# Reworked first gather, ranking order and gate transposes between the router and the first expert item

A Trainium2 kernel in raw Bass, reviewed for correctness before it was run.

## The reference

~~~python
import math
import jax
import jax.numpy as jnp
from jax import lax
import numpy as np
D_MODEL = 1024
BATCH = 1
SEQ = 256
DEPTH = 1
D_MIX = D_MODEL
CONV_WIDTH = D_MIX // 2
CONV_GROUPS = 8
CONV_K = 3
GLA_WIDTH = D_MIX - CONV_WIDTH
GLA_HEADS = 4
GLA_DV = GLA_WIDTH // GLA_HEADS
GLA_DK = GLA_DV // 2
GLA_RANK = 16
GLA_NORMALIZER = 16.0
GLA_CHUNK = 64
N_EXPERTS = 32
TOP_K = 4
D_FF = D_MODEL
SWIGLU_LIMIT = 7.0
SWIGLU_ALPHA = 1.702
MOE_BLOCK = 256
RMS_EPS = 1e-5
D_IN = 3 * CONV_WIDTH + 2 * GLA_HEADS * GLA_DK + 2 * GLA_WIDTH + GLA_RANK
kernel_name = "hybrid_conv_gla_moe_block"
def rmsnorm(x, g):
    xf = x.astype(jnp.float32)
    y = xf * lax.rsqrt(jnp.mean(xf * xf, axis=-1, keepdims=True) + RMS_EPS)
    return (y * g.astype(jnp.float32)).astype(x.dtype)
def gla_chunked(q, k, v, log_a):
    bsz, nh, s, dk = q.shape
    dv = v.shape[-1]
    n = s // GLA_CHUNK
    q = q.reshape(bsz, nh, n, GLA_CHUNK, dk)
    k = k.reshape(bsz, nh, n, GLA_CHUNK, dk)
    v = v.reshape(bsz, nh, n, GLA_CHUNK, dv)
    b = jnp.cumsum(log_a.reshape(bsz, nh, n, GLA_CHUNK, dk), axis=3)
    b_last = b[..., -1:, :]
    q_dec = q * jnp.exp(b)
    k_dec = k * jnp.exp(-b)
    mask = jnp.tril(jnp.ones((GLA_CHUNK, GLA_CHUNK), dtype=bool))
    scores = jnp.where(mask, jnp.einsum('bhncd,bhnjd->bhncj', q_dec, k_dec), 0.0)
    o_intra = jnp.einsum('bhncj,bhnjv->bhncv', scores, v)
    kv = jnp.einsum('bhncd,bhncv->bhndv', k * jnp.exp(b_last - b), v)
    decay = jnp.exp(b_last[..., 0, :])
    def step(state, inp):
        dec, kv_n = inp
        return dec[..., None] * state + kv_n, state
    init = jnp.zeros((bsz, nh, dk, dv), q.dtype)
    _, s_before = lax.scan(step, init, (jnp.moveaxis(decay, 2, 0), jnp.moveaxis(kv, 2, 0)))
    s_before = jnp.moveaxis(s_before, 0, 2)
    o_inter = jnp.einsum('bhncd,bhndv->bhncv', q_dec, s_before)
    return (o_intra + o_inter).reshape(bsz, nh, s, dv)
def hybrid_mixer(h, w_in, conv_w, w_gk_up, b_gk_up, gla_norm_g, w_out):
    bsz, s, _ = h.shape
    sizes = [CONV_WIDTH, CONV_WIDTH, CONV_WIDTH, GLA_HEADS * GLA_DK, GLA_HEADS * GLA_DK,
             GLA_WIDTH, GLA_WIDTH, GLA_RANK]
    splits = [int(v) for v in np.cumsum(sizes)[:-1]]
    proj = h @ w_in
    u_h, gate_b, gate_c, q, k, v, g_out, gk_low = jnp.split(proj, splits, axis=-1)
    u = gate_c * u_h
    u_pad = jnp.pad(u, ((0, 0), (CONV_K - 1, 0), (0, 0)))
    conv = conv_w[0] * u_pad[:, 0:s]
    for i in range(1, CONV_K):
        conv = conv + conv_w[i] * u_pad[:, i:i + s]
    y_conv = gate_b * conv
    gk = gk_low @ w_gk_up + b_gk_up
    log_a = jax.nn.log_sigmoid(gk.astype(jnp.float32)) / GLA_NORMALIZER
    def heads(t, d):
        return t.astype(jnp.float32).reshape(bsz, s, GLA_HEADS, d).transpose(0, 2, 1, 3)
    o = gla_chunked(heads(q, GLA_DK) * (GLA_DK ** -0.5), heads(k, GLA_DK),
                    heads(v, GLA_DV), heads(log_a, GLA_DK))
    o = rmsnorm(o, gla_norm_g)
    o = o.transpose(0, 2, 1, 3).reshape(bsz, s, GLA_WIDTH).astype(h.dtype)
    y_gla = o * jax.nn.silu(g_out)
    return jnp.concatenate([y_conv, y_gla], axis=-1) @ w_out
def moe(h, w_router, b_router, w_gate_up, b_gate_up, w_down, b_down):
    bsz, s, d = h.shape
    t = bsz * s
    xf = h.reshape(t, d)
    logits = (xf @ w_router + b_router).astype(jnp.float32)
    top_v, top_i = lax.top_k(logits, TOP_K)
    gates = jax.nn.softmax(top_v, axis=-1).astype(h.dtype)
    tk = t * TOP_K
    e_flat = top_i.reshape(tk).astype(jnp.int32)
    tok_flat = jnp.repeat(jnp.arange(t, dtype=jnp.int32), TOP_K)
    gate_flat = gates.reshape(tk)
    counts = jnp.zeros((N_EXPERTS,), jnp.int32).at[e_flat].add(1)
    padded = ((counts + MOE_BLOCK - 1) // MOE_BLOCK) * MOE_BLOCK
    pad_end = jnp.cumsum(padded)
    pad_start = pad_end - padded
    grp_start = jnp.cumsum(counts) - counts
    order = jnp.argsort(e_flat, stable=True)
    e_sorted = e_flat[order]
    dest = pad_start[e_sorted] + (jnp.arange(tk, dtype=jnp.int32) - grp_start[e_sorted])
    n_rows = (-(-tk // MOE_BLOCK)) * MOE_BLOCK + N_EXPERTS * MOE_BLOCK
    n_blocks = n_rows // MOE_BLOCK
    row_tok = jnp.full((n_rows,), t, jnp.int32).at[dest].set(tok_flat[order])
    row_gate = jnp.zeros((n_rows,), h.dtype).at[dest].set(gate_flat[order])
    block_expert = jnp.minimum(
        jnp.searchsorted(pad_end, jnp.arange(n_blocks, dtype=jnp.int32) * MOE_BLOCK, side='right'),
        N_EXPERTS - 1).astype(jnp.int32)
    x_pad = jnp.concatenate([xf, jnp.zeros((1, d), xf.dtype)], axis=0)
    x_blocks = x_pad[row_tok].reshape(n_blocks, MOE_BLOCK, d)
    def expert_block(args):
        xb, eid = args
        gu = xb @ w_gate_up[eid] + b_gate_up[eid]
        gate = jnp.minimum(gu[:, :D_FF], SWIGLU_LIMIT)
        up = jnp.clip(gu[:, D_FF:], -SWIGLU_LIMIT, SWIGLU_LIMIT)
        glu = gate * jax.nn.sigmoid(gate * SWIGLU_ALPHA)
        return ((up + 1.0) * glu) @ w_down[eid] + b_down[eid]
    out = lax.map(expert_block, (x_blocks, block_expert)).reshape(n_rows, d)
    y = jnp.zeros((t + 1, d), h.dtype).at[row_tok].add(out * row_gate[:, None])[:t]
    return y.reshape(bsz, s, d)
def setup_inputs(seed: int = 0) -> dict:
    key = jax.random.key(seed)
    ks = jax.random.split(key, 17)
    f32 = jnp.float32
    def nrm(k, shape, scale):
        return jax.random.normal(k, shape, f32) * scale
    return {
        "x": nrm(ks[0], (BATCH, SEQ, D_MODEL), 1.0),
        "norm_mix_g": 1.0 + nrm(ks[1], (DEPTH, D_MODEL), 0.02),
        "w_in": nrm(ks[2], (DEPTH, D_MODEL, D_IN), D_MODEL ** -0.5),
        "conv_w": nrm(ks[3], (DEPTH, CONV_K, CONV_WIDTH), CONV_K ** -0.5),
        "w_gk_up": nrm(ks[4], (DEPTH, GLA_RANK, GLA_HEADS * GLA_DK), GLA_RANK ** -0.5),
        "b_gk_up": nrm(ks[5], (DEPTH, GLA_HEADS * GLA_DK), 0.1),
        "gla_norm_g": 1.0 + nrm(ks[6], (DEPTH, GLA_DV), 0.02),
        "w_out": nrm(ks[7], (DEPTH, D_MIX, D_MODEL), D_MIX ** -0.5),
        "norm_ffn_g": 1.0 + nrm(ks[8], (DEPTH, D_MODEL), 0.02),
        "w_router": nrm(ks[9], (DEPTH, D_MODEL, N_EXPERTS), D_MODEL ** -0.5),
        "b_router": nrm(ks[10], (DEPTH, N_EXPERTS), 0.01),
        "w_gate_up": nrm(ks[11], (DEPTH, N_EXPERTS, D_MODEL, 2 * D_FF), D_MODEL ** -0.5),
        "b_gate_up": nrm(ks[12], (DEPTH, N_EXPERTS, 2 * D_FF), 0.02),
        "w_down": nrm(ks[13], (DEPTH, N_EXPERTS, D_FF, D_MODEL), D_FF ** -0.5),
        "b_down": nrm(ks[14], (DEPTH, N_EXPERTS, D_MODEL), 0.02),
        "norm_final_g": 1.0 + nrm(ks[15], (D_MODEL,), 0.02),
    }
def reference(x, norm_mix_g, w_in, conv_w, w_gk_up, b_gk_up, gla_norm_g, w_out,
              norm_ffn_g, w_router, b_router, w_gate_up, b_gate_up, w_down, b_down,
              norm_final_g):
    for l in range(DEPTH):
        h = rmsnorm(x, norm_mix_g[l])
        x = x + hybrid_mixer(h, w_in[l], conv_w[l], w_gk_up[l], b_gk_up[l],
                             gla_norm_g[l], w_out[l])
        h = rmsnorm(x, norm_ffn_g[l])
        x = x + moe(h, w_router[l], b_router[l], w_gate_up[l], b_gate_up[l],
                    w_down[l], b_down[l])
    return rmsnorm(x, norm_final_g)
_drawn_inputs = setup_inputs
def setup_inputs(seed=0):
    import zlib
    import numpy as np
    out = dict(_drawn_inputs(seed))
    spreads = {}
    factors = {'gla_norm_g': 3.248,
     'b_router': 2.917,
     'b_gate_up': 6.225,
     'b_down': 7.204,
     'norm_final_g': 2.868}
    for name, (base, spread) in spreads.items():
        noise = np.random.default_rng([zlib.crc32(name.encode()), seed]).standard_normal(out[name].shape)
        drawn = base * np.exp(spread * noise) if base else spread * noise
        out[name] = jnp.asarray(drawn.astype(out[name].dtype))
    for name, factor in factors.items():
        out[name] = (out[name] * factor).astype(out[name].dtype)
    return out
~~~

## The kernel before

This version passed the check below.

Parts that the change does not touch are left out, as marked.

~~~python
import numpy as np
import concourse.bass as bass
from concourse import mybir
from contextlib import ExitStack
P = 128
D = 1024
T = 256
TT = T // P
KT = D // P
CONV = 512
CT = CONV // P
TAPS = 3
HEADS = 4
DK = 64
DV = 128
PAIRS = HEADS // 2
CH = 64
NCH = T // CH
RANK = 16
QUAD = 32
NORMALIZER = 16.0
E = 32
TOP = 4
F = 1024
LIMIT = 7.0
ALPHA = 1.702
EPS = 1e-5
SLOTS = 64
BLOCKS = T // SLOTS
EXTRA = T * TOP // SLOTS
TABLE = E + 2 * EXTRA
SPLITS = P // E
assert SPLITS == 4
COL_BGK, COL_GLA, COL_CONV, COL_FFN = 0, 2, 3, 3 + TAPS * CT
NCOLS = COL_FFN + KT
FIRST_KS = ((0, 1), (1, 2), (2, 4), (4, KT))
GPAD = 64
CHUNK = 4096
SLOT_BYTES = 4 * CHUNK
RING = 12
BIG = 3.0e38
MIX_CHUNKS = 8
MIX_SLOTS = 6
QK, VV, GG, UU, CC, BB, WO = range(7)
BLOCKED = (GG, UU, CC, BB)
PRODUCTS, SUMS, PARTS, QUADS = 7, 4, 4, 4
FIRST, SECOND = PRODUCTS * len(BLOCKED), PRODUCTS * (len(BLOCKED) + 1)
ITEM_CHUNKS = 6
HALF = 512
FREE = 11
ORDER = (FREE, 2, 3, 4, 5, 6, 7, 8, 9, 0, 1, 10)
IN_PARTS = {10: 2, 12: 4, 13: 2, 14: 2, 15: 2, 16: 2, 17: 2}
QUARTER = 256
BY_K = CHUNK // KT
HALVES = (0, 4 * BY_K, 8 * BY_K)
PIECES = {(E - 1, 3): HALVES, (E - 2, 4): HALVES, (E - 2, 5): HALVES,
          (E - 1, 4): (0, 2 * BY_K, 4 * BY_K, 8 * BY_K), (E - 1, 5): (0, 2 * BY_K, 6 * BY_K, 8 * BY_K)}
LAST = (E - 1) * ITEM_CHUNKS
SPARE = [ORDER[(LAST + ITEM_CHUNKS + j) % RING] for j in range(RING - ITEM_CHUNKS)]
DMA_SCRATCH = 1024
LOW = DMA_SCRATCH + 544
KEPT = 31168
# ... lines 63 to 69 left out
LOAD_ORDER = load_order()
PLACE_IN_ORDER = {item_chunk: g for g, item_chunk in enumerate(LOAD_ORDER)}
def place_in_order(it, j):
    return PLACE_IN_ORDER[it, j] if isinstance(it, int) else LAST + j
LOOP_FROM, LOOP_TO = 6, E - 4
PAIRED = range(LOOP_FROM, LOOP_TO)
COUNT_AT, FILL_AT, SUMS_AT, ROWS_AT = 4, 5, 4, (4, 5)
# ... lines 77 to 98 left out
LOADS = loads_by_chunk()
# ... lines 100 to 109 left out
def build(nc, x, x_cols, cols_in, w_qk, w_in, w_gk_down, w_gk_up, w_out, w_router, b_router, w_expert, b_gate_up, w_down_last, b_down, norm_final_g, out):
# ... lines 111 to 113 left out
    ALU = mybir.AluOpType
    ACT = mybir.ActivationFunctionType
    AX = mybir.AxisListType
# ... lines 117 to 120 left out
    with ctx:
        def sem(name):
            return ctx.enter_context(nc.semaphore(name))
# ... lines 124 to 200 left out
        slot1x = at("slot1x", [P, BLOCKS, P], slot_at(SPARE[0]) + 12288)
        act_last = at("act_last", [P, F // P, SLOTS], slot_at(SPARE[0]) + 14336)
        x_t_last = at("x_t_last", [P, KT, SLOTS], slot_at(SPARE[1]))
        p_t_last = at("p_t_last", [P, T], slot_at(SPARE[1]) + 2048)
        def act_of(it):
# ... lines 206 to 210 left out
        bank = [ctx.enter_context(nc.psum_tensor(f"bank{i}", [P, 512], f32)) for i in range(4)]
        y2 = [ctx.enter_context(nc.psum_tensor(f"y{t}", [P, 2, HALF], f32)) for t in range(TT)]
# ... lines 213 to 284 left out
        s_le = sem("logits_exp")
        s_cho = sem("chosen_ready")
        s_rk = sem("ranked")
        s_cnt = sem("counted")
        s_more = sem("more_ready")
        s_pref = sem("prefix_ready")
        s_hot = sem("hot_ready")
        s_tab = sem("table_summed")
        s_items = sem("items_ready")
        s_table = sem("table_ready")
        s_gt = sem("gates_transposed")
        s_gtk = sem("gates_t_ready")
        s_p0 = sem("first_p_row_ready")
        s_p = sem("p_row_ready")
        s_xg = sem("x_gathered")
        s_xr_a = sem("first_x_row_half_ready")
        s_xT_a = sem("first_x_half_turned")
        s_xt_a = sem("first_x_t_half_ready")
        s_xr = sem("x_row_ready")
        s_xT = sem("x_turned")
        s_xt = sem("x_t_ready")
        s_pt = sem("p_transposed")
        s_ptk = sem("p_t_ready")
        s_guk = sem("gate_up_kept")
        s_gu = sem("gate_up_transposed")
        s_gur = sem("gate_up_biased")
        s_gl = sem("gate_limited")
        s_ul = sem("up_limited")
        s_um = sem("up_times_gate")
        s_sig = sem("sigmoid_ready")
        s_av = sem("activation_ready")
# ... lines 316 to 336 left out
        PROJ = [(QK, 0), (QK, 1), ("gk", 0), (VV, 0), (VV, 1)]
        TURN_BANK = ((0, 3), (5, 6))
# ... lines 339 to 343 left out
            return chunk_view(BLOCKED[c], KT)[:, 4 * half:4 * half + 4, 2 * P * m:2 * P * (m + 1)]
        def h_block(half, t):
            return h_t[:, 4 * half:4 * half + 4, t * P:(t + 1) * P]
        def out_block(n, m, half):
            k = slice(0, CT) if half else slice(CT, KT)
            return ring[mix_slot(WO + n)][:, :].rearrange("p (q k c) -> p q k c", q=2, k=KT)[:, m, k, :]
        def y_block(half, t):
            k = slice(0, CT) if half else slice(CT, KT)
            return y_t[:, k, t * P:(t + 1) * P]
        def quad_of(x, m, t):
            return x[:, 2 * m:2 * m + 2, t * P:(t + 1) * P]
        out_a, out_b, out_c, out_d = ([bank[i][:, 0:2 * P] for i in banks] for banks in ((5, 1), (6, 4), (7, 7), (4, 2)))
        acc_a, acc_b, acc_c, acc_d = (bank[i][:, 0:2 * P].rearrange("p (a t) -> p a t", a=2) for i in (1, 2, 3, 0))
        def weights(it, j):
            return ring[expert_slot(it, j)][:, :].rearrange("p (k a n) -> p k a n", k=4, a=2)
        block = ctx.enter_context(nc.Block())
        @block.sync
        def _(sp):
            for i, (k0, k1) in enumerate(FIRST_KS):
                c = slice(GPAD + k0 * T if i else 0, GPAD + k1 * T)
                src = x_cols[P * c.start:P * c.stop].rearrange("(p n) -> p n", p=P)
                sp.dma_start(g_h[:, c], src).then_inc(s_xc[i], 16)
            sp.dma_start(wgk[:, :, :], w_gk_down.rearrange("p (k r) -> p k r", k=KT)).then_inc(s_small, 16)
            sp.dma_start(wgu[:, :, :], w_gk_up.rearrange("r (a p) -> r a p", p=P)).then_inc(s_small, 16)
            for t in range(TT):
                sp.dma_start(xs[:, t, :], x_v[:, t, :]).then_inc(s_x[t], 16)
            for c in range(1, MIX_CHUNKS):
                if c == MIX_SLOTS:
                    sp.dma_start(ring[FREE][:, :], w_expert[0, 0][:, 0:CHUNK]).then_inc(s_slot[FREE], 16)
                if c >= MIX_SLOTS:
                    sp.wait_ge(s_pj, PROJ.index((c - MIX_SLOTS, 1)) + 1)
# ... lines 375 to 464 left out
            sp.wait_ge(s_fin, 1)
            sp.dma_start(out_v[:, 0, HALF:D], y_out[:, 0, HALF:D]).then_inc(s_out, 16)
            sp.wait_ge(s_fin1, 1)
            sp.dma_start(out_v[:, 0, 0:HALF], y_out[:, 0, 0:HALF]).then_inc(s_out, 16)
            sp.wait_ge(s_fin, 2)
            sp.wait_ge(s_fin1, 2)
            sp.dma_start(out_v[:, 1, 0:HALF], y_out[:, 1, 0:HALF]).then_inc(s_out, 16)
            sp.wait_ge(s_fin, 3)
            sp.wait_ge(s_fin1, 3)
            sp.dma_start(out_v[:, 1, HALF:D], y_out[:, 1, HALF:D]).then_inc(s_out, 16)
            sp.wait_ge(s_out, 16 * 4)
        @block.gpsimd
        def _(pool):
# ... lines 478 to 497 left out
            link(pool.iota(slot1[:, :], pattern=[[0, 2], [1, SLOTS]], base=1,
                           channel_multiplier=0, allow_small_or_imprecise_dtypes=True))
            link(pool.iota(block_c[:, :], pattern=[[SLOTS, BLOCKS - 1]], base=SLOTS,
                           channel_multiplier=0, allow_small_or_imprecise_dtypes=True))
            link(pool.iota(boff_c[:, :], pattern=[[P, BLOCKS - 1]], base=P,
# ... lines 503 to 514 left out
            pool.wait_ge(s_used, LAST + ITEM_CHUNKS - RING + 1)
            pool.iota(slot1x[:, :, :], pattern=[[SLOTS, BLOCKS], [0, 2], [1, SLOTS]], base=1,
                      channel_multiplier=0, allow_small_or_imprecise_dtypes=True).then_inc(s_slot1x, 1)
            link(pool.memset(minus_half[:, :], -0.5))
# ... lines 519 to 523 left out
        def _(act_e):
            act_e.preload_act_table_set("natural_log_exp_and_others")
            for i, (k0, k1) in enumerate(FIRST_KS):
                c = slice(k0 * HALF, k1 * HALF)
                src = w_qk[P * c.start:P * c.stop].rearrange("(p n) -> p n", p=P)
                act_e.dma_start(ring[mix_slot(QK)][:, c], src).then_inc(s_qk[i], 16)
            act_e.dma_start(cols[:, :], cols_in).then_inc(s_cols, 16)
            act_e.wait_ge(s_const, 1)
            def square_sum(t, junk):
                act_e.activation(junk, xs[:, t, :], ACT.Square, accum_out=ss[:, t:t + 1]).then_inc(s_ss, 1)
            roots = [0]
            def rsqrt(t, total, plus):
# ... lines 536 to 565 left out
            def keep_part(c, p, product, src):
                act_e.wait_ge(s_prod, PRODUCTS * c + product)
                act_e.copy(parts_of[:, p, :, :], src).then_inc(s_part, 1)
            def keep_parts(c):
                act_e.wait_ge(s_quad, QUADS * c)
# ... lines 571 to 593 left out
            def keep_x2(turned, t, k0, k1, src_bank):
                act_e.wait_ge(s_tr, turned)
                c0 = k0 % 4 * P
                act_e.copy(h2[:, t, k0:k1, :],
                           src_bank[:, c0:c0 + (k1 - k0) * P].rearrange("p (a t) -> p a t", t=P)).then_inc(s_trA, 1)
            squares_done = [TT]
            def square_part(i, t, c0, c1):
                act_e.wait_ge(s_ss, squares_done[0])
                act_e.activation(bank[0][:, 0:c1 - c0], xs[:, t, c0:c1], ACT.Square, accum_out=ss3[:, i:i + 1]).then_inc(s_ss, 1)
                squares_done[0] += 1
            keep_x2(1, 0, 0, 4, bank[0])
# ... lines 605 to 613 left out
            keep_x2(3, 0, 4, 8, bank[3])
            keep_x2(4, 1, 0, 4, bank[5])
            act_e.wait_ge(s_x2, 8)
            square_part(3, 1, 768, 1024)
            act_e.wait_ge(s_parts, 1)
            act_e.copy(parts_sb[:, :], bank[4][:, P:2 * P]).then_inc(s_partk, 1)
            keep_x2(5, 1, 6, 8, bank[6])
            act_e.wait_ge(s_x2, 9)
            square_part(4, 1, 512, 768)
            act_e.wait_ge(s_rest, 2)
            act_e.wait_ge(s_ss, TT + 5)
            rsqrt(1, ss3[:, 4:5], rest[:, 2:3])
            act_e.wait_ge(s_lgk, 1)
            act_e.activation(ex[:, :, :], ex[:, :, :], ACT.Exp).then_inc(s_le, 1)
            for f in range(2):
                act_e.wait_ge(s_xg, 1)
                act_e.copy(x_row[:, f * 256:(f + 1) * 256], bank[3][:, f * 256:(f + 1) * 256]).then_inc((s_xr_a, s_xr)[f], 1)
            act_e.preload_act_table_set("sigmoid_and_others")
            def keep_gathered(it):
                act_e.wait_ge(s_xg, it + 1)
                act_e.copy(x_row[:, :], bank[3][:, :]).then_inc(s_xr, 1)
            def keep_p_t(it):
                act_e.wait_ge(s_pt, it + 1)
                act_e.copy(p_t_of(it)[:, :], bank[3][:, 0:T]).then_inc(s_ptk, 1)
            def keep_gate_up(it, h):
                act_e.wait_ge(s_used, used_after(it, 2 * h + 1))
                act_e.copy(gu_sb[:, h, :], bank[h][:, :]).then_inc(s_guk, 1)
            def sigmoid(it, h):
                act_e.wait_ge(s_gl, it * 2 + (h + 1))
                act_e.activation(act_of(it)[:, 4 * h:4 * h + 4, :], gu_b[:, 0, :, :], ACT.Sigmoid, scale=ALPHA).then_inc(s_sig, 1)
            def keep_z(it):
                act_e.wait_ge(s_dn, it + 1)
                act_e.copy(z[:, :], bank[0][:, :]).then_inc(s_z, 1)
            def evacuate(it, following):
                keep_p_t(it)
# ... lines 649 to 671 left out
            def squares(h, t, done, junk):
                c = slice(h * QUARTER, (h + 1) * QUARTER)
                act_e.activation(junk, y2[t][:, :, c], ACT.Square,
                                 accum_out=ssh[:, h, t:t + 1]).then_inc(done, 1)
            def last_item():
                act_e.preload_act_table_set("natural_log_exp_and_others")
                act_e.wait_ge(s_dnl, 1)
                act_e.copy(z[:, 0:QUARTER], bank[1][:, 0:QUARTER]).then_inc(s_zl, 1)
                act_e.wait_ge(s_yl, 2)
                squares(0, 0, s_sq, gu_sb[:, 0, :])
                act_e.wait_ge(s_xg2, 1)
                squares(0, 1, s_sq, x_t[:, :, :])
                act_e.wait_ge(s_dn, E)
                act_e.copy(z[:, QUARTER:HALF], bank[0][:, 0:QUARTER]).then_inc(s_z, 1)
            for it in range(LOOP_FROM):
                evacuate(it, it + 1)
# ... lines 688 to 712 left out
            act_e.wait_ge(s_pow, 1)
            scale(0, 0, HALF)
            act_e.wait_ge(s_pow, 2)
            scale(1, 0, QUARTER)
            scale(1, HALF, HALF + QUARTER)
        @block.vector
        def _(dve):
# ... lines 720 to 750 left out
            def twice(row):
                return row[:, :].rearrange("p (a t) -> p a t", a=1).broadcast_to([P, 2, T])
            def keep_scaled(n):
                what, i = PROJ[n]
# ... lines 755 to 895 left out
            dve.tensor_tensor(wr_g[:, :, :], wr[:, :, :],
                              cols[:, COL_FFN:COL_FFN + KT].rearrange("p (k a) -> p k a", a=1).broadcast_to([P, KT, E]),
                              ALU.mult).then_inc(s_wr, 1)
            dve.tensor_reduce(ident4[:, :], ident[:, :].rearrange("p (c e) -> p e c", c=SPLITS), AX.X, ALU.add).then_inc(s_id4, 1)
            dve.wait_ge(s_slot[mix_slot(WO)], 16)
            for n, done in enumerate((s_wsum, s_wsum2)):
# ... lines 902 to 944 left out
            def add_product(n, m, t, src):
                c = slice(HALF * n + 2 * P * m, HALF * n + 2 * P * (m + 1))
                dve.tensor_tensor(xs[:, t, c], xs[:, t, c], src[n], ALU.add).then_inc((s_xo, s_x2)[n], 1)
            dve.wait_ge(s_prod, FIRST + 1)
            add_product(0, 0, 0, out_a)
# ... lines 950 to 1000 left out
            def rank_and_place(t):
                dve.wait_ge(s_rk, t + 1)
                link(dve.scalar_tensor_tensor(out=rank1[:, t, :], in0=bank[5][:, t * E:(t + 1) * E], scalar=1.0,
                                              in1=chosen[:, t, :], op0=ALU.add, op1=ALU.mult))
                dve.tensor_scalar(p_row[:, t, :], slot1[:, 0:SLOTS], rank1[:, t, 0:1], rstd[:, t:t + 1],
                                  ALU.is_equal, ALU.mult).then_inc(s_p0, 1)
            dve.memset(four[:, :, TOP:8], BIG)
# ... lines 1008 to 1033 left out
            rank_and_place(1)
            link(dve.tensor_tensor(ex[:, :, :], lg[:, :, :], lmax[:, :, 0:1].broadcast_to([P, TT, E]), ALU.subtract))
            dve.sem_inc(s_lgk, 1)
            dve.wait_ge(s_le, 1)
            link(dve.tensor_tensor(ex[:, :, :], ex[:, :, :], chosen[:, :, :], ALU.mult))
            link(dve.tensor_reduce(ngt[:, :], ex[:, :, :], AX.X, ALU.add))
            link(dve.reciprocal(ngt[:, :], ngt[:, :]))
            dve.tensor_tensor(gates[:, :, :], ex[:, :, :],
                              ngt[:, :].rearrange("p (t a) -> p t a", a=1).broadcast_to([P, TT, E]), ALU.mult).then_inc(s_gtk, 1)
            dve.wait_ge(s_gtk, 1)
            def place_rows(e, slots):
                for t in range(TT):
                    dve.tensor_scalar(p_row[:, t, :], slots, rank1[:, t, ds(e, 1)], rstd[:, t:t + 1],
                                      ALU.is_equal, ALU.mult)
            def place_gates(e, slots2):
                for t in range(TT):
                    ins = dve.tensor_scalar(p_gate[:, t, :], slots2, rank1[:, t, ds(e, 1)],
                                            gates[:, t, ds(e, 1)], ALU.is_equal, ALU.mult)
                ins.then_inc(s_p, 1)
            def keep_turned(it):
                dve.wait_ge(s_xT, it + 1)
                g = cols[:, COL_FFN:COL_FFN + KT].rearrange("p (a f s) -> p a f s", a=2, s=1)
                dve.tensor_tensor(x_t_of(it)[:, :, :].rearrange("p (a f) s -> p a f s", a=2),
                                  bank[3][:, :].rearrange("p (f a s) -> p a f s", f=4, a=2),
                                  g.broadcast_to([P, 2, 4, SLOTS]), ALU.mult).then_inc(s_xt, 1)
            dve.tensor_copy(gates4[:, :, :, :], gates[:, :, :].rearrange("p t (a e) -> p t a e", a=1)
                            .broadcast_to([P, TT, SPLITS, E])).then_inc(s_gtk, 1)
            for i in range(2):
                dve.wait_ge((s_xT_a, s_xT)[i], 1)
                f = slice(2 * i, 2 * i + 2)
                dve.tensor_tensor(x_t[:, :, :].rearrange("p (a f) s -> p a f s", a=2)[:, :, f, :],
                                  bank[(2, 4)[i]][:, 0:256].rearrange("p (f a s) -> p a f s", f=2, a=2),
                                  cols[:, COL_FFN:COL_FFN + KT].rearrange("p (a f s) -> p a f s", a=2, s=1)[:, :, f, :]
                                  .broadcast_to([P, 2, 2, SLOTS]), ALU.mult).then_inc((s_xt_a, s_xt)[i], 1)
            place_gates(0, slot1[:, :])
            dve.wait_ge(s_gt, 1)
            dve.tensor_copy(gates_t[:, :, :], bank[6][:, 0:T].rearrange("e (t p) -> e t p", t=TT)).then_inc(s_gtk, 1)
            dve.wait_ge(s_cnt, 1)
            link(dve.tensor_copy(cnt[:, :], bank[7][0:E, 256:257]))
            dve.tensor_scalar(more[:, :], block_c[:, :], cnt[:, 0:1], None, ALU.is_lt).then_inc(s_more, 1)
            dve.wait_ge(s_bias, 16)
            def place_extras():
                dve.wait_ge(s_pref, 1)
                link(dve.tensor_reduce(n_f[0:1, 0:1], bank[3][0:1, 64:64 + BLOCKS - 1], AX.X, ALU.add))
                dve.tensor_scalar(n_items[0:1, 0:1], n_f[0:1, 0:1], float(E), None, ALU.add).then_inc(s_items, 1)
                link(dve.tensor_copy(place[:, :], bank[3][0:E, 0:BLOCKS - 1]))
                tot = BLOCKS - 1
                for b in range(1, BLOCKS - 1):
                    for a in range(b):
                        link(dve.tensor_tensor(place[:, b:b + 1], place[:, b:b + 1], bank[3][0:E, tot + a:tot + a + 1], ALU.add))
# ... lines 1084 to 1093 left out
            def activate_half(it, e, h):
# ... lines 1095 to 1097 left out
                dve.tensor_tensor(gu_b[:, :, :, :],
                                  bank[2][:, :].rearrange("p (f a s) -> p a f s", a=2, f=4),
                                  bias_t[:, :, 4 * h:4 * h + 4, ds(e, 1)]
                                  .broadcast_to([P, 2, 4, SLOTS]), ALU.add).then_inc(s_gur, 1)
                dve.wait_ge(s_gur, it * 2 + (h + 1))
                dve.tensor_scalar(gu_b[:, 0, :, :], gu_b[:, 0, :, :], LIMIT, None, ALU.min).then_inc(s_gl, 1)
# ... lines 1104 to 1112 left out
            def place_next(it):
                dve.wait_ge(s_pt, it + 1)
                place_rows(it + 1, slot1[:, 0:SLOTS])
                place_gates(it + 1, slot1[:, :])
            def activate(it):
# ... lines 1118 to 1125 left out
            def activate_last_two():
                a, b = E - 2, E - 1
                place_next(a)
                for h in range(2):
                    dve.wait_ge(s_gb, h + 1)
                    dve.tensor_copy(g_bc[:, h * HALF:(h + 1) * HALF], bank[3][:, :]).then_inc(s_gbk, 1)
                activate_half(a, a, 0)
                keep_turned(b)
# ... lines 1134 to 1136 left out
            def times_g(h, t, done):
                def part(x):
                    return x.rearrange("p (a n) -> p a n", a=2)[:, :, h * QUARTER:(h + 1) * QUARTER]
                dve.tensor_tensor(part(y_out[:, t, :]), y2[t][:, :, h * QUARTER:(h + 1) * QUARTER], part(g_bc[:, :]),
                                  ALU.mult).then_inc(done, 1)
            for it in range(LOOP_FROM):
# ... lines 1143 to 1152 left out
            with dve.If(n > E):
                dve.wait_ge(s_slot1x, 1)
                with dve.Fori(E, n) as it:
# ... lines 1156 to 1158 left out
                    dve.wait_ge(s_pt, it)
                    place_rows(e, s1[:, ds(b, SLOTS)])
                    place_gates(e, s1[:, ds(b, P)])
                    keep_turned(it)
# ... lines 1163 to 1179 left out
            dve.wait_ge(s_pow, 1)
            dve.tensor_scalar(y_out[:, 0, HALF:D], y_out[:, 0, HALF:D], rstd[:, 0:1], None, ALU.mult).then_inc(s_fin, 1)
            dve.wait_ge(s_pow, 2)
            for nn in range(2):
                c0 = nn * HALF + QUARTER
                dve.scalar_tensor_tensor(out=y_out[:, 1, c0:c0 + QUARTER], in0=y2[1][:, nn, QUARTER:HALF], scalar=rstd[:, 1:2],
                                         in1=g_bc[:, c0:c0 + QUARTER], op0=ALU.mult, op1=ALU.mult).then_inc(s_fin, 1)
        @block.tensor
        def _(pe):
# ... lines 1189 to 1320 left out
            for b in range(2):
                for a in range(PAIRS):
                    for t in range(TT):
                        h = 2 * a + b
                        c0 = a * T + t * P
                        mm(bank[(7, 4)[b]][:, c0:c0 + P], v_row[:, t, h * DV:(h + 1) * DV], sc[:, t, h, :],
                           start=a == 0 and t == 0, stop=False, skip_group_check=True)
            for a in range(PAIRS):
                for n in range(1, NCH):
                    for b in range(2):
                        r = slice(DK * b, DK * (b + 1))
                        c0 = a * T + n * CH
                        ins = mm(bank[(7, 4)[b]][:, c0:c0 + CH], state[r, n - 1, a, b, :], q_dec[r, a, n * CH:(n + 1) * CH],
                                 start=False, stop=a == 1 and n == NCH - 1, skip_group_check=True)
                        if a == 1 and n == NCH - 1:
                            ins.then_inc(s_o, 1)
# ... lines 1337 to 1342 left out
            pe.wait_ge(s_ygla, 2)
            def idle(n):
                for _ in range(n):
                    mm(bank[1][:, 0:P], ones[:, :], before[:, :], start=True, stop=True)
            def multiply_rows(acc, y, w, first, last, ks=range(CT)):
                for k in ks:
                    ins = mm(acc, y[:, k, :], w[:, k, :], start=first and k == 0, stop=last and k == CT - 1, skip_group_check=True)
                if CT - 1 in ks:
                    ins.then_inc(s_prod, 1)
# ... lines 1352 to 1371 left out
            def transpose_x(t, k0, k1):
                for k in range(k0, k1):
                    ins = nc.tensor.transpose(bank[TURN_BANK[t][k // 4]][:, k % 4 * P:(k % 4 + 1) * P],
                                              xs[:, t, k * P:(k + 1) * P], ident[:, :])
                ins.then_inc(s_tr, 1)
            def logits(ks, first=False, last=False):
                dst = bank[2][:, 0:P].rearrange("p (a e) -> p a e", a=SPLITS)
                for k in ks:
                    ins = mm(dst, h2[:, 1, k, :], wr_g[:, k, :].rearrange("p (a e) -> p a e", a=1).broadcast_to([P, SPLITS, E]),
                             start=first and k == ks[0], stop=last and k == ks[-1])
                if last:
                    ins.then_inc(s_lg, 1)
            def logits_in_parts():
                for i in range(KT // SPLITS):
                    for c in range(SPLITS):
                        k = i * SPLITS + c
                        ins = mm(bank[4][c * E:(c + 1) * E, P:2 * P], wr_g[:, k, :], h2[:, 0, k, :],
                                 start=i == 0, stop=i == KT // SPLITS - 1)
                ins.then_inc(s_parts, 1)
            def sum_parts():
                pe.wait_ge(s_partk, 1)
                mm(bank[4][:, 0:E], parts_sb[:, :], ident4[:, :], start=True, stop=True).then_inc(s_lg, 1)
            def gather(ts=range(TT)):
                for t in ts:
                    for a in range(2):
                        ins = mm(bank[3][a * SLOTS:(a + 1) * SLOTS, :], p_row[:, t, :], xs[:, t, a * HALF:(a + 1) * HALF],
                                 start=t == 0, stop=t == TT - 1)
                if TT - 1 in ts:
                    ins.then_inc(s_xg, 1)
            out_project_blocked()
            pe.wait_ge(s_slot[mix_slot(WO + 1)], 16 * 2)
            multiply_rows(out_a[1], y_block(0, 0), out_block(1, 0, 0), True, False)
            pe.wait_ge(s_wsum2, 2)
            multiply_rows(out_d[1], h_block(0, 1), out_block(1, 1, 0), True, False)
            pe.wait_ge(s_xo, 8)
            transpose_x(0, 0, 4)
            pe.wait_ge(s_wsum2, 3)
            pe.wait_ge(s_x2, 1)
            multiply_rows(out_a[1], y_sums[:, 1, :, :], out_block(1, 0, 0), False, True)
            multiply_rows(out_b[1], y_block(1, 0), out_block(1, 0, 1), True, True)
            pe.wait_ge(s_x2, 2)
            multiply_rows(out_d[1], h_block(1, 1), out_block(1, 1, 1), False, True)
            pe.wait_ge(s_x2, 6)
            transpose_x(0, 4, 6)
# ... lines 1416 to 1421 left out
            pe.wait_ge(s_wr, 1)
            pe.wait_ge(s_trA, 2)
            logits_in_parts()
            pe.wait_ge(s_wsum2, 4)
            pe.wait_ge(s_x2, 8)
            multiply_rows(out_c[1], y_block(1, 1), out_block(1, 0, 1), False, True, range(2))
            transpose_x(1, 6, 8)
            pe.wait_ge(s_id4, 1)
            sum_parts()
            multiply_rows(out_c[1], y_block(1, 1), out_block(1, 0, 1), False, True, range(2, CT))
            pe.wait_ge(s_trA, 3)
            logits(range(0, 2), first=True)
            pe.wait_ge(s_x2, 9)
            pe.wait_ge(s_trA, 4)
            transpose_x(1, 4, 6)
            logits(range(2, 4))
            logits(range(6, 8))
            pe.wait_ge(s_const, 3)
            pe.wait_ge(s_cho, 1)
            mm(bank[5][:, 0:E], before[:, :], chosen[:, 0, :], start=True, stop=True).then_inc(s_rk, 1)
            pe.wait_ge(s_trD, 1)
            logits(range(4, 6), last=True)
            pe.wait_ge(s_p0, 1)
            mm(bank[5][:, E:2 * E], ones[:, :], chosen[:, 0, :], start=True, stop=False)
            gather([0])
            pe.wait_ge(s_cho, 2)
            mm(bank[5][:, E:2 * E], before[:, :], chosen[:, 1, :], start=False, stop=True).then_inc(s_rk, 1)
            for t in range(TT):
                ins = mm(bank[7][0:E, 256:257], chosen[:, t, :], ones[:, 0:1], start=t == 0, stop=t == TT - 1)
            ins.then_inc(s_cnt, 1)
            idle(1)
            pe.wait_ge(s_p0, 2)
            gather([1])
            idle(2)
            nb = BLOCKS - 1
            def turn_gathered(it):
                pe.wait_ge(s_xr, it + 1)
                for f in range(4):
                    ins = nc.tensor.transpose(bank[3][:, f * P:(f + 1) * P], x_row[:, f * P:(f + 1) * P], ident[:, :])
                ins.then_inc(s_xT, 1)
            def turn_first():
                for i in range(2):
                    pe.wait_ge((s_xr_a, s_xr)[i], 1)
                    for f in range(2 * i, 2 * i + 2):
                        ins = nc.tensor.transpose(bank[(2, 4)[i]][:, f % 2 * P:(f % 2 + 1) * P], x_row[:, f * P:(f + 1) * P], ident[:, :])
                    ins.then_inc((s_xT_a, s_xT)[i], 1)
                    idle(1 - i)
                pe.wait_ge(s_gtk, 2)
                for t in range(TT):
                    ins = nc.tensor.transpose(bank[6][:, t * P:(t + 1) * P],
                                              gates4[:, t, :, :].rearrange("p a e -> p (a e)"), ident[:, :])
                ins.then_inc(s_gt, 1)
            turn_first()
            def count_extras():
                pe.wait_ge(s_more, 1)
                mm(bank[3][0:E, 0:nb], before[0:E, 0:E], more[:, :], start=True, stop=True)
                mm(bank[3][0:E, nb:2 * nb], ones[0:E, 0:E], more[:, :], start=True, stop=True)
                mm(bank[3][0:1, 64:64 + nb], ones[0:E, 0:1], more[:, :], start=True, stop=True).then_inc(s_pref, 1)
            def fill_table():
                pe.wait_ge(s_hot, 1)
                for a in range(2):
                    for b in range(nb):
# ... lines 1484 to 1487 left out
            def start_sums():
                pe.wait_ge(s_gtk, 3)
                pe.wait_ge(s_bdn, 16)
                for t in range(TT):
                    for nn in range(2):
                        i = 2 * t + nn
                        mm(y_ps[t][nn][:, :], gates_t[i * E:(i + 1) * E, t, :], bdn[i * E:(i + 1) * E, :],
                           start=False, stop=False, skip_group_check=True, tile_position=(i * E, 0))
            def gate_up(it, j, ks):
                h = j // 2
# ... lines 1498 to 1501 left out
                for kk in ks:
# ... lines 1503 to 1507 left out
                    for a in range(2):
                        ins = mm(bank[h][a * SLOTS:(a + 1) * SLOTS, :], x_t_of(it)[:, k, :], w[:, kk, a, :],
                                 start=k == 0, stop=k == KT - 1)
                    if isinstance(it, int) and it == 0 and j == 0 and kk < 3:
# ... lines 1512 to 1516 left out
            def down(it, j, ks):
# ... lines 1518 to 1521 left out
                for kk in ks:
# ... lines 1523 to 1525 left out
                    for a in range(2):
                        ins = mm(bank[0][a * SLOTS:(a + 1) * SLOTS, :], act_of(it)[:, k, :], w[:, kk, a, :],
                                 start=k == 0, stop=k == KT - 1)
                    if isinstance(it, int) and it == 0 and kk == 1:
# ... lines 1530 to 1549 left out
            def gather_next(it):
                pe.wait_ge(s_p, number(it) + 2)
                pe.wait_ge(s_ptk, number(it) + 1)
                gather()
            def scatter(it):
                pe.wait_ge(s_z, number(it) + 1)
                first = isinstance(it, int) and it == 0
                if first:
                    pe.wait_ge(s_gtk, 3)
                    pe.wait_ge(s_more, 1)
                for t in range(TT):
                    for nn in range(2):
                        r = slice(nn * SLOTS, (nn + 1) * SLOTS)
                        mm(y_ps[t][nn][:, :], p_t_of(it)[r, t * P:(t + 1) * P], z[r, :],
                           start=first, stop=False, skip_group_check=True).then_inc(s_y, 1)
            def products(it, following):
                known = it if isinstance(it, int) else None
                if known == 0:
                    pe.wait_ge(s_xt_a, 1)
                else:
                    pe.wait_ge(s_xt, number(it) + 1)
                gate_up(it, 0, range(4))
                turn_gates(it)
                gate_up(it, 1, range(4))
                if known == COUNT_AT:
                    pe.wait_ge(s_ptk, known + 1)
                    count_extras()
                if known == FILL_AT:
                    pe.wait_ge(s_ptk, known + 1)
                    fill_table()
                gate_up(it, 2, range(0, 2))
                if known == SUMS_AT:
                    start_sums()
                turn(it, 0)
                gate_up(it, 2, range(2, 4))
                gate_up(it, 3, range(4))
                pe.wait_ge(s_av, number(it) * 2 + 1)
                down(it, 4, range(0, 2))
                turn(it, 1)
                down(it, 4, range(2, 4))
                if known == COUNT_AT:
                    pe.wait_ge(s_hot, 1)
                if known == FILL_AT:
                    pe.wait_ge(s_table, 1)
                if following is not None:
# ... lines 1595 to 1599 left out
                scatter(it)
                if known in ROWS_AT:
                    t = ROWS_AT.index(known)
                    for nn in range(2):
                        mm(y_ps[t][nn][:, :], ident[:, :], xs[:, t, nn * HALF:(nn + 1) * HALF],
                           start=False, stop=False, skip_group_check=True)
            def broadcast_g(h):
                for k in range(4 * h, 4 * h + 4):
                    ins = mm(bank[3][:, k % 4 * P:(k % 4 + 1) * P], ident[0:KT, k:k + 1].broadcast_to([KT, P]), g8[:, :],
                             start=True, stop=True)
                ins.then_inc(s_gb, 1)
            def down_half(h, ks):
                w = ring[expert_slot(E - 1, 4 + h)][:, :].rearrange("p (k a n) -> p k a n", k=KT, a=2)
                for k in ks:
                    if k * BY_K in PIECES[E - 1, 4 + h]:
                        pe.wait_ge(s_piece[E - 1, 4 + h][PIECES[E - 1, 4 + h].index(k * BY_K)], 16)
                    for a in range(2):
                        ins = mm(bank[1 - h][a * SLOTS:(a + 1) * SLOTS, 0:QUARTER], act_last[:, k, :], w[:, k, a, :],
                                 start=k == 0, stop=k == KT - 1)
                return ins
            def scatter_half(h, done):
                for t in range(TT):
                    for nn in range(2):
                        r = slice(nn * SLOTS, (nn + 1) * SLOTS)
                        c = slice(h * QUARTER, (h + 1) * QUARTER)
                        mm(y_ps[t][nn][:, c], p_t_last[r, t * P:(t + 1) * P], z[r, c],
                           start=False, stop=False, skip_group_check=True).then_inc(done, 1)
            def products_last_two():
                a, b = E - 2, E - 1
# ... lines 1629 to 1685 left out
            with pe.If(n > E):
                with pe.Fori(E, n) as it:
                    pe.wait_ge(s_p, it + 1)
                    pe.wait_ge(s_ptk, it)
                    gather()
                    turn_gathered(it)
                    products(it, None)
_INS = ["x", "x_cols", "cols", "w_qk", "w_in", "w_gk_down", "w_gk_up", "w_out", "w_router", "b_router", "w_expert", "b_gate_up",
# ... lines 1694 to 1725 left out
def kernel(**inputs):
# ... lines 1727 to 1733 left out
    for name in _INS:
        a = _np.ascontiguousarray(inputs[name])
        arrays[f"in_{name}"] = a
        args.append(nc.dram_tensor(f"in_{name}", a.shape, _mybir.dt.from_np(a.dtype), kind="ExternalInput").ap())
    args.append(nc.dram_tensor("out", (1, T, D), _mybir.dt.float32, kind="ExternalOutput").ap())
# ... lines 1739 to 1742 left out
~~~

## The change

The change shortens the path from the router's choice to the first expert's matmuls. The first gather is cut into two column halves that land in different PSUM banks, so ScalarE can evacuate the first half while the second half is still being multiplied. The first rank matmul is issued ahead of the remaining logits. The spread and transpose of the gates move behind the first expert's activations and its first gate-up chunk, and some filler matmuls are dropped.

~~~diff
--- before.py
+++ after.py
@@ -296,8 +296,9 @@
         s_gtk = sem("gates_t_ready")
         s_p0 = sem("first_p_row_ready")
         s_p = sem("p_row_ready")
         s_xg = sem("x_gathered")
+        s_xg_a = sem("first_rows_half_gathered")
         s_xr_a = sem("first_x_row_half_ready")
         s_xT_a = sem("first_x_half_turned")
         s_xt_a = sem("first_x_t_half_ready")
         s_xr = sem("x_row_ready")
@@ -355,8 +356,9 @@
         out_a, out_b, out_c, out_d = ([bank[i][:, 0:2 * P] for i in banks] for banks in ((5, 1), (6, 4), (7, 7), (4, 2)))
         acc_a, acc_b, acc_c, acc_d = (bank[i][:, 0:2 * P].rearrange("p (a t) -> p a t", a=2) for i in (1, 2, 3, 0))
         def weights(it, j):
             return ring[expert_slot(it, j)][:, :].rearrange("p (k a n) -> p k a n", k=4, a=2)
+        FIRST_ROWS = (3, 5)
         block = ctx.enter_context(nc.Block())
         @block.sync
         def _(sp):
             for i, (k0, k1) in enumerate(FIRST_KS):
@@ -625,10 +627,10 @@
             rsqrt(1, ss3[:, 4:5], rest[:, 2:3])
             act_e.wait_ge(s_lgk, 1)
             act_e.activation(ex[:, :, :], ex[:, :, :], ACT.Exp).then_inc(s_le, 1)
             for f in range(2):
-                act_e.wait_ge(s_xg, 1)
-                act_e.copy(x_row[:, f * 256:(f + 1) * 256], bank[3][:, f * 256:(f + 1) * 256]).then_inc((s_xr_a, s_xr)[f], 1)
+                act_e.wait_ge((s_xg_a, s_xg)[f], 1)
+                act_e.copy(x_row[:, f * 256:(f + 1) * 256], bank[FIRST_ROWS[f]][:, f * 256:(f + 1) * 256]).then_inc((s_xr_a, s_xr)[f], 1)
             act_e.preload_act_table_set("sigmoid_and_others")
             def keep_gathered(it):
                 act_e.wait_ge(s_xg, it + 1)
                 act_e.copy(x_row[:, :], bank[3][:, :]).then_inc(s_xr, 1)
@@ -1055,17 +1057,17 @@
                 g = cols[:, COL_FFN:COL_FFN + KT].rearrange("p (a f s) -> p a f s", a=2, s=1)
                 dve.tensor_tensor(x_t_of(it)[:, :, :].rearrange("p (a f) s -> p a f s", a=2),
                                   bank[3][:, :].rearrange("p (f a s) -> p a f s", f=4, a=2),
                                   g.broadcast_to([P, 2, 4, SLOTS]), ALU.mult).then_inc(s_xt, 1)
-            dve.tensor_copy(gates4[:, :, :, :], gates[:, :, :].rearrange("p t (a e) -> p t a e", a=1)
-                            .broadcast_to([P, TT, SPLITS, E])).then_inc(s_gtk, 1)
             for i in range(2):
                 dve.wait_ge((s_xT_a, s_xT)[i], 1)
                 f = slice(2 * i, 2 * i + 2)
                 dve.tensor_tensor(x_t[:, :, :].rearrange("p (a f) s -> p a f s", a=2)[:, :, f, :],
                                   bank[(2, 4)[i]][:, 0:256].rearrange("p (f a s) -> p a f s", f=2, a=2),
                                   cols[:, COL_FFN:COL_FFN + KT].rearrange("p (a f s) -> p a f s", a=2, s=1)[:, :, f, :]
                                   .broadcast_to([P, 2, 2, SLOTS]), ALU.mult).then_inc((s_xt_a, s_xt)[i], 1)
+            dve.tensor_copy(gates4[:, :, :, :], gates[:, :, :].rearrange("p t (a e) -> p t a e", a=1)
+                            .broadcast_to([P, TT, SPLITS, E])).then_inc(s_gtk, 1)
             place_gates(0, slot1[:, :])
             dve.wait_ge(s_gt, 1)
             dve.tensor_copy(gates_t[:, :, :], bank[6][:, 0:T].rearrange("e (t p) -> e t p", t=TT)).then_inc(s_gtk, 1)
             dve.wait_ge(s_cnt, 1)
@@ -1390,15 +1392,23 @@
                 ins.then_inc(s_parts, 1)
             def sum_parts():
                 pe.wait_ge(s_partk, 1)
                 mm(bank[4][:, 0:E], parts_sb[:, :], ident4[:, :], start=True, stop=True).then_inc(s_lg, 1)
-            def gather(ts=range(TT)):
-                for t in ts:
+            def gather():
+                for t in range(TT):
                     for a in range(2):
                         ins = mm(bank[3][a * SLOTS:(a + 1) * SLOTS, :], p_row[:, t, :], xs[:, t, a * HALF:(a + 1) * HALF],
                                  start=t == 0, stop=t == TT - 1)
-                if TT - 1 in ts:
-                    ins.then_inc(s_xg, 1)
+                ins.then_inc(s_xg, 1)
+            def gather_first(t):
+                for f in range(2):
+                    for a in range(2):
+                        c = slice(f * QUARTER, (f + 1) * QUARTER)
+                        ins = mm(bank[FIRST_ROWS[f]][a * SLOTS:(a + 1) * SLOTS, c], p_row[:, t, :],
+                                 xs[:, t, a * HALF + f * QUARTER:a * HALF + (f + 1) * QUARTER],
+                                 start=t == 0, stop=t == TT - 1, skip_group_check=True)
+                    if t == TT - 1:
+                        ins.then_inc((s_xg_a, s_xg)[f], 1)
             out_project_blocked()
             pe.wait_ge(s_slot[mix_slot(WO + 1)], 16 * 2)
             multiply_rows(out_a[1], y_block(0, 0), out_block(1, 0, 0), True, False)
             pe.wait_ge(s_wsum2, 2)
@@ -1433,27 +1443,26 @@
             logits(range(0, 2), first=True)
             pe.wait_ge(s_x2, 9)
             pe.wait_ge(s_trA, 4)
             transpose_x(1, 4, 6)
-            logits(range(2, 4))
-            logits(range(6, 8))
             pe.wait_ge(s_const, 3)
             pe.wait_ge(s_cho, 1)
             mm(bank[5][:, 0:E], before[:, :], chosen[:, 0, :], start=True, stop=True).then_inc(s_rk, 1)
+            logits(range(2, 4))
+            logits(range(6, 8))
             pe.wait_ge(s_trD, 1)
             logits(range(4, 6), last=True)
             pe.wait_ge(s_p0, 1)
             mm(bank[5][:, E:2 * E], ones[:, :], chosen[:, 0, :], start=True, stop=False)
-            gather([0])
+            gather_first(0)
             pe.wait_ge(s_cho, 2)
             mm(bank[5][:, E:2 * E], before[:, :], chosen[:, 1, :], start=False, stop=True).then_inc(s_rk, 1)
             for t in range(TT):
                 ins = mm(bank[7][0:E, 256:257], chosen[:, t, :], ones[:, 0:1], start=t == 0, stop=t == TT - 1)
             ins.then_inc(s_cnt, 1)
             idle(1)
             pe.wait_ge(s_p0, 2)
-            gather([1])
-            idle(2)
+            gather_first(1)
             nb = BLOCKS - 1
             def turn_gathered(it):
                 pe.wait_ge(s_xr, it + 1)
                 for f in range(4):
@@ -1464,9 +1473,9 @@
                     pe.wait_ge((s_xr_a, s_xr)[i], 1)
                     for f in range(2 * i, 2 * i + 2):
                         ins = nc.tensor.transpose(bank[(2, 4)[i]][:, f % 2 * P:(f % 2 + 1) * P], x_row[:, f * P:(f + 1) * P], ident[:, :])
                     ins.then_inc((s_xT_a, s_xT)[i], 1)
-                    idle(1 - i)
+            def turn_gates4():
                 pe.wait_ge(s_gtk, 2)
                 for t in range(TT):
                     ins = nc.tensor.transpose(bank[6][:, t * P:(t + 1) * P],
                                               gates4[:, t, :, :].rearrange("p a e -> p (a e)"), ident[:, :])
@@ -1568,8 +1577,10 @@
                     pe.wait_ge(s_xt_a, 1)
                 else:
                     pe.wait_ge(s_xt, number(it) + 1)
                 gate_up(it, 0, range(4))
+                if known == 0:
+                    turn_gates4()
                 turn_gates(it)
                 gate_up(it, 1, range(4))
                 if known == COUNT_AT:
                     pe.wait_ge(s_ptk, known + 1)
~~~

## The check

The check is the build for the chip, then a run in the instruction-level simulator with its race detector on. The run must end, and the outputs must be finite and agree with the reference within bounds. The ways it can end:

A. it passes
B. a data race: two accesses to the same memory (SBUF, PSUM or DRAM) that nothing orders, a PSUM bank conflict among them
C. a semaphore race: a wait that different increments can meet, or an increment or clear that is not ordered with a wait and can change what the wait sees
D. deadlock or hang: instructions wait on each other for ever, whether the build finds the cycle, the simulator stops, or the run times out
E. NaN or inf turns up in an output or on the way
F. wrong values: finite, but they differ from the reference by more than the check allows
G. a read of memory that was never written or still holds another tile's data, or an access out of bounds
H. the build refuses the kernel: no space, an operand or instruction that the hardware rules do not allow, or a check of the builder such as low-precision accumulation
I. the chip stops the program with an error

## The review, before the run

**PSUM bank 5, the riskiest place.** `FIRST_ROWS = (3, 5)` puts the second half of the first gather in `bank[5][..., 256:512]`. The ranks live in the same bank at columns 0:32 and 32:64. The TensorE order after the change is:

1. `mm(bank[5][:, E:2 * E], ones, chosen[:, 0, :], start=True, stop=False)` opens the rank sum for tile 1.
2. `gather_first(0)`, at f=1, issues two matmuls into bank 5 with `start=t == 0`, which is True. They cover partitions 0:64 and 64:128.
3. `mm(bank[5][:, E:2 * E], before, chosen[:, 1, :], start=False, stop=True)` is meant to add to step 1.

The columns are disjoint, but that does not protect the open sum. The Trainium skill's PSUM page says a starting matmul clears the written-bits of the whole 2 KiB bank on every quadrant it touches, leaving the data in place. The two matmuls of step 2 touch all four quadrants, so the bits of columns 32:64 are clear when step 3 runs. Step 3 overwrites instead of adding.

The old code placed `gather([0])` in bank 3, so nothing came between the two halves of this sum. The unchanged kernel confirms whole-bank clearing in the simulator: the intra-chunk GLA matmuls use `start=a == 0 and t == 0` once per bank and rely on the other columns being clear.

**Consequence.** `rank1[:, 1, :]` loses the count of tile 0's tokens. An expert has about 256·4/32 = 32 tokens, about 16 per tile, so tile 1's ranks restart at 1 and collide with tile 0's. `p_row` then selects two tokens for most used slots. The gather sums their rows, and the scatter returns one mixed result to both. All numbers stay finite, and the mixture output is wrong by far more than rounding. `cnt` is computed separately in bank 7 and stays right, so the item count and loops are unaffected.

`skip_group_check=True` on the gather silences a group check on those matmuls but does not keep the bits. A checker could still object to step 3, which lacks the flag; that is a small chance of a refusal.

**The gather's own sum.** Its bits in bank 3 and in bank 5 columns 256:512 survive until `gather_first(1)`, because step 3 has no start. The two `a` halves are in different quadrants. Safe.

**Bank 5 ordering.**
- `keep_x2(4, 1, 0, 4, bank[5])` precedes `pe.wait_ge(s_trA, 4)`.
- VectorE's read of rank 0 ends before `s_p0` reaches 1, and its read of rank 1 before `s_p0` reaches 2.
- ScalarE's read of the second half precedes `s_xr`, which `turn_first` waits on before any scatter. Safe.

**Semaphores.** `s_xg_a` gets one increment against one wait of 1. `s_xg` still gets one from the first gather, so `it + 1` holds later. `s_gtk` is raised only by VectorE, in the order gates, `gates4`, `gates_t`, matching waits 1, 2 and 3.

**Deadlock.** VectorE needs `s_xT_a` and `s_xT`, both raised by `turn_first`, before it writes `gates4`. TensorE reaches `turn_gates4` after `gate_up(0, 0)`, whose activations VectorE has already supplied. VectorE's `s_gt` wait is then met, and `scatter(0)` waits for `s_gtk` 3. Moving the `s_cho` wait ahead of the two logits groups is safe, since those groups raise nothing.

**Bank 6 and bank 3.** Bank 6 is free after `s_trD`, and `gates_t` is copied before the first scatter overwrites it. Bank 3 is reused by `turn_gates` only after `s_xr_a`.

**Shapes.** The `xs` slice has 256 columns, matching the output slice. ScalarE reads bank 3 at 0:256 and bank 5 at 256:512, exactly what was written.

The place that deserves the least trust is the rank sum left open in bank 5 across `gather_first(0)`.

Chances: A 4%, B 2%, C 1%, D 2%, E 1%, F 85%, G 1%, H 3%, I 1%.

Forecast: F

## The result

The version gave wrong values.

~~~text
output 0 (1, 256, 1024): relative error 3.378e-01 (under 2e-2 is asked for); farthest at (0, 240, 654): 0.6790254712104797 for 6.256947994232178
~~~

## The repair

A later version passed the same check. Against the failing version:

~~~diff
--- before.py
+++ after.py
@@ -351,19 +351,19 @@
         def y_block(half, t):
             k = slice(0, CT) if half else slice(CT, KT)
             return y_t[:, k, t * P:(t + 1) * P]
         def quad_of(x, m, t):
             return x[:, 2 * m:2 * m + 2, t * P:(t + 1) * P]
         out_a, out_b, out_c, out_d = ([bank[i][:, 0:2 * P] for i in banks] for banks in ((5, 1), (6, 4), (7, 7), (4, 2)))
         acc_a, acc_b, acc_c, acc_d = (bank[i][:, 0:2 * P].rearrange("p (a t) -> p a t", a=2) for i in (1, 2, 3, 0))
         def weights(it, j):
             return ring[expert_slot(it, j)][:, :].rearrange("p (k a n) -> p k a n", k=4, a=2)
-        FIRST_ROWS = (3, 5)
+        FIRST_ROWS = (3, 4)
         block = ctx.enter_context(nc.Block())
         @block.sync
         def _(sp):
             for i, (k0, k1) in enumerate(FIRST_KS):
                 c = slice(GPAD + k0 * T if i else 0, GPAD + k1 * T)
                 src = x_cols[P * c.start:P * c.stop].rearrange("(p n) -> p n", p=P)
                 sp.dma_start(g_h[:, c], src).then_inc(s_xc[i], 16)
             sp.dma_start(wgk[:, :, :], w_gk_down.rearrange("p (k r) -> p k r", k=KT)).then_inc(s_small, 16)
             sp.dma_start(wgu[:, :, :], w_gk_up.rearrange("r (a p) -> r a p", p=P)).then_inc(s_small, 16)
~~~

## Why

**The fault.** Bank 5 holds a sum that is still open when another matmul with a start flag writes the same bank. The TensorE stream of the failing version is, in this order:

1. `mm(bank[5][:, E:2 * E], ones[:, :], chosen[:, 0, :], start=True, stop=False)` puts tile 0's count per expert into columns 32:64 on all 128 partitions.
2. `gather_first(0)` runs with `FIRST_ROWS = (3, 5)`. For f = 1 it issues two matmuls into bank 5, columns 256:512, one on partitions 0:64 and one on 64:128. Both have `start=t == 0`, which is true.
3. `mm(bank[5][:, E:2 * E], before[:, :], chosen[:, 1, :], start=False, stop=True)` should add tile 1's ranks to the counts from step 1.

The Trainium skill's page "PSUM — Partial Sum Buffer" says that a starting matmul clears the written-bits of the whole 2 KiB bank in each 32-partition quadrant that it writes, and leaves the data. The two matmuls of step 2 write all four quadrants. So columns 32:64 still hold the counts, but their bits are clear, and step 3 overwrites the counts. That the columns are disjoint does not help.

**From there to the message.** `rank_and_place(1)` forms `rank1[:, 1, :]` as (bank 5 + 1) × `chosen`. Without tile 0's counts, each expert's ranks in tile 1 start again at 1, the same numbers tile 0 already uses. `p_row` compares these ranks with `slot1`, so one slot matches a token in each tile. The gather adds the two scaled rows, the expert works on the sum, and `p_gate` hands the one result back to both tokens.

Nothing becomes infinite, and nothing is unordered. `cnt` comes from bank 7 and stays right, so the item count is not touched. The run therefore ends with finite, wrong output: relative error 3.378e-01 against 2e-2. The farthest element is at token 240, which lies in tile 1. The mechanism harms tile 0's tokens too, so that position fits it but does not prove it.

**The repair.** The only line that changes is `FIRST_ROWS = (3, 4)`. Step 2 now starts in banks 3 and 4, and no start falls in bank 5 between steps 1 and 3. This cures the cause and does not merely silence a check.

Bank 4 is free at that point. `sum_parts` writes tile 0's logits there with `stop=True`, and tile 0's choice has to be made from these before `s_p0` reaches 1, which TensorE awaits before `gather_first(0)`. The lines that read them are not printed. No matmul into bank 4 comes between the two calls of `gather_first`. The transposes that `turn_first` puts into bank 4 wait for `s_xr`, that is, for ScalarE's copy of the gathered half.

The earlier rank matmul for tile 0, `turn_gates4`, the later `gates4` copy, the dropped `idle` calls and `s_xg_a` are all the same in the passing version, so none of them causes the failure by itself.

**Another order in bank 5.** Moving step 1 to just before step 3 would not do: its start would clear the bits of the gather's columns 256:512, and `gather_first(1)` would overwrite the first half of that sum. Issuing steps 1 and 3 together ahead of `gather_first(0)` would satisfy the bit rule, but VectorE could then read tile 1's ranks from bank 5 while `gather_first(0)` writes that bank, a bank conflict unless a wait orders the two (not run).

**Not settled.** No dump of `rank1` is shown. Whether the group check would have objected without `skip_group_check=True` on the gather is not shown either. With the flag there, the kernel was built and ran to its end.

## On a chip

Yes: trn2 would lose tile 0's counts in the same way and return wrong numbers with no error. This rests on the Trainium skill's PSUM page, which reports as measured that a second start in the same bank and quadrant makes the first group's next matmul overwrite its partial sum; this kernel itself was not run on a chip.

## The review in hindsight

The review named the fault and the right letter. The deciding step was to write the TensorE stream out in order and ask what a start does to the sum still open: "the bits of columns 32:64 are clear when step 3 runs. Step 3 overwrites instead of adding." It then followed the lost counts through `rank1` and `p_row` to finite, wrong output, and noted that `cnt` in bank 7 is separate, which ruled out a hang from a wrong item count.

One supporting argument is weaker than stated. The review says the unchanged GLA matmuls confirm whole-bank clearing in the simulator. They do so if earlier matmuls had set the bits of the other columns of banks 7 and 4; the review does not establish that. The skill's rule carried the forecast without this argument.

The review closed the other suspicions one by one: the gather's own sum, the counts on `s_gtk`, and the new order around `turn_gates4`. The repaired version keeps all of that code and passes.

## What to carry to other kernels

When a matmul group moves to another PSUM bank, list every group still open in that bank, from its start to its last accumulation, and look for a start flag inside that span. Disjoint columns do not protect an open sum, because a start clears the written-bits of the whole bank in the quadrants it writes. Test each reordering in both directions, since the older group's start can equally clear the newer group's bits. In this run the fault raised no race and no error, and the chip raises none for it either; the comparison of the output with a reference showed it.
